# A change to a kernel

A Trainium2 kernel in raw Bass. Each change is traced through the code before it is run; then its result is given, and at the end why.

## The inputs

From the reference program:

~~~python
D_MODEL = 1024
BATCH = 1
SEQ = 512
DEPTH = 1
CTX_LEN = 256
GRID_W = 64
D_MIX = D_MODEL
D_ATTN = D_MIX // 2
D_CONV = D_MIX - D_ATTN
HEAD_DIM = 64
N_Q_HEADS = D_ATTN // HEAD_DIM
N_KV_HEADS = 2
GROUP = N_Q_HEADS // N_KV_HEADS
ROPE_AXIS_DIM = HEAD_DIM // 2
ROPE_THETA = 10000.0
Q_BLOCK = 128
CONV_WIDTH = 31
CONV_PAD = (CONV_WIDTH - 1) // 2
EPS = 1e-6
Q_LO, Q_HI = 0, D_ATTN
K_LO, K_HI = Q_HI, Q_HI + N_KV_HEADS * HEAD_DIM
V_LO, V_HI = K_HI, K_HI + N_KV_HEADS * HEAD_DIM
ZA_LO, ZA_HI = V_HI, V_HI + D_ATTN
GLU_LO, GLU_HI = ZA_HI, ZA_HI + 2 * D_CONV
ZC_LO, ZC_HI = GLU_HI, GLU_HI + D_CONV
D_IN = ZC_HI
N_MIXERS = 2
MIX_WIDTH = 3 * D_MODEL // 4
MEM_WIDTH = D_MODEL - MIX_WIDTH
MEM_HEADS = 4
MEM_HEAD_DIM = MEM_WIDTH // MEM_HEADS
MEM_TOKENS = 256
RWKV_HEADS = MIX_WIDTH // HEAD_DIM
DECAY_LORA = 64
ICLR_LORA = 64
GATE_LORA = 128
RWKV_COLS = 3 * MIX_WIDTH + DECAY_LORA + ICLR_LORA + GATE_LORA
RWKV_IN = RWKV_COLS + MEM_WIDTH
D_FF = 4 * D_MODEL
def setup_inputs(seed=0):
    out = dict(first_inputs(seed))
    for name, value in second_inputs(seed + 1).items():
        if name != "x":
            out[name + "_2"] = value
    return out
def setup_inputs(seed=0):
    import zlib
    import numpy as np
    out = dict(_drawn_inputs(seed))
    spreads = {}
    factors = {'ctx': 3.117,
     'b_mod': 2.964,
     'q_norm_w': 8.0,
     'k_norm_w': 8.0,
     'conv_b': 7.034,
     'conv_ln_w': 3.613,
     'conv_ln_b': 8.0,
     'b_pw': 5.864,
     'mem_norm_g_2': 8.0,
     'mem_q_norm_g_2': 8.0,
     'mem_k_norm_g_2': 8.0,
     'rw_w2_2': 4.837,
     'rw_a0_2': 3.578,
     'rw_k_k_2': 11.239,
     'rw_lnx_g_2': 11.696,
     'rw_lnx_b_2': 55.264,
     'norm_ffn_g_2': 3.637,
     'rw_r_k_2': 3.107}
    for name, (base, spread) in spreads.items():
        noise = np.random.default_rng([zlib.crc32(name.encode()), seed]).standard_normal(out[name].shape)
        drawn = base * np.exp(spread * noise) if base else spread * noise
        out[name] = jnp.asarray(drawn.astype(out[name].dtype))
    for name, factor in factors.items():
        out[name] = (out[name] * factor).astype(out[name].dtype)
    return out
~~~

## The kernel

This version passes the check below. Parts that the changes do not touch are left out, as marked.

~~~python
from contextlib import ExitStack
import numpy as np
import concourse.bass as bass
from concourse import mybir
F32 = mybir.dt.float32
F32R = mybir.dt.float32r
ALU = mybir.AluOpType
ACT = mybir.ActivationFunctionType
AX = mybir.AxisListType.X
P = 128
D = 1024
DK = D // P
S = 512
SC = 256
SM = 256
DH = 64
NQ = 4
CK = 4
TAPS = 31
PAD = (TAPS - 1) // 2
SKEYS = SC + S
KT = SKEYS // P
MT = SM // P
NP = 6
C = 64
NC = S // C
G = 4
NG = NC // G
LEVELS = (2, 4, 8, 16, 32)
FF = 4096 // P
HALVES = 2
FH_TILES = FF // HALVES
# ... lines 33 to 40 left out
RING = 6
SBUF_AT, SBUF_WORDS = 4128, 57344
UNITS = NQ * 2 * (S // P)
# ... lines 44 to 50 stand in the diff
       ("g_mix", 8), ("g_ffn", 8), ("g_mem", 8), ("mqn", 1), ("mkn", 1), ("cc", 16)]
AT = {}
# ... lines 53 to 68 left out
BLOCKS = (["kmem0", "kmem1"]
# ... lines 70 to 75 left out
          + [f"mix{m}" for m in range(DK)]
          + [n for h in range(HALVES)
# ... lines 78 to 85 stand in the diff
assert len(BESIDE_CHAIN) == NC - 1
def beside_level(p, b):
# ... lines 88 to 93 stand in the diff
        o.extend((n, 1, None) for n in names)
# ... lines 95 to 104 stand in the diff
        if i < UNITS:
            o.append((f"s{i}", 2, pair % 3 * 2))
            pair += 1
        if 0 <= i - AHEAD < UNITS:
# ... lines 109 to 115 stand in the diff
    add(*(f"out{m}" for m in range(DK)), "h1_sum", "wdad", "gd", "qm0", "hs8", "qm1", "hs9")
    single = 0
# ... lines 118 to 151 left out
def psum_plan():
    last, count, at, plan = [None] * 8, [0] * 8, 0, {}
    for name, n, pinned in psum_order():
        here = at % 8 if pinned is None else pinned
        count[here] += 1
        before = []
# ... lines 158 to 163 left out
        at = here + n
    return plan
def last_product(block):
# ... lines 167 to 173 stand in the diff
    with ExitStack() as ctx:
        room = [SBUF_AT]
# ... lines 176 to 183 left out
        def over(name, base, at, *shape):
            return nc.alloc_sbuf_tensor_at(name, list(shape), F32R, offset=4 * (placed[base] + at))
        def sem(name):
            return ctx.enter_context(nc.semaphore(name))
        ring = sb("ring", P, RING, D)
        X = sb("residual", P, DK, S)
        U = sb("normed", P, DK, S)
        CAT = sb("mixed", P, DK, S)
# ... lines 192 to 197 left out
        HS = sb("head_squares", P, 2, S)
        HR = sb("head_rstd", P, 2, S)
        RS = sb("rstd", P, 2, S)
        QW = sb("weighted", P, S)
        T12 = sb("t1_t2", P, 2, S)
        T1, T2 = T12[:, 0, :], T12[:, 1, :]
        MOD = sb("mod_cols", P, 3, DK, 2)
        SMALLT = sb("small_temps", P, 256)
        WORKW = 22656
        work = sb("work", P, WORKW)
# ... lines 208 to 217 left out
        SQ = region(0, DK, S)
        CV = region(4 * S, CK, S)
        MEM = region(8 * S, DK, SM)
        CTX = region(12 * S, DK, SC)
        PR = region(8 * S, AHEAD + 1, SKEYS)
        PT = region(8 * S + (AHEAD + 1) * SKEYS, 2, SKEYS)
        at = 16 * S
        GLU = region(at, CK, S + 2 * PAD); at += CK * (S + 2 * PAD)
        QZ = region(at, 2, NQ, S); at += 2 * NQ * S
        KTT = region(at, SKEYS); at += SKEYS
        VT = region(at, KT, P); at += SKEYS
        ZC = region(at, CK, S); at += CK * S
        ZA = region(at, NQ, S); at += NQ * S
        CT = region(at, S); at += S
        MODROW = [T12[:].rearrange("p a b -> p (a b)"), region(at, D)]
        at = 0
# ... lines 234 to 248 left out
        MPT = region(half + 6 * S, 2, SM)
# ... lines 250 to 257 stand in the diff
        UH = over("normed_high", "mixed", 0, P, DK, S)
        UL = over("normed_low", "normed", 0, P, DK, S)
        assert half + DK * S <= 2 * FH_TILES * S and 2 * FH_TILES * S + 4 * D <= WORKW
        def col(name, i=0, rows=slice(0, P)):
            return SV[rows, AT[name] + i:AT[name] + i + 1]
        def cols(name, i, n):
            return SV[:, AT[name] + i:AT[name] + i + n]
        def tab(name):
            return TB[:, TAT[name][0]:TAT[name][0] + TAT[name][1]]
# ... lines 267 to 277 left out
        slot = [sem(f"slot_loaded{i}") for i in range(RING)]
# ... lines 279 to 281 left out
        squares, rstd, normed = sem("squares_ready"), sem("rstd_ready"), sem("normed_ready")
        res_squares = sem("residual_squares_ready")
# ... lines 284 to 287 left out
        head_sq, head_rs = sem("head_squares_ready"), sem("head_rstd_ready")
        q_ready, k_ready = sem("q_ready"), sem("k_ready")
        zeroed = sem("zeroed")
        negmax, probs_scaled, pt_used = sem("negmax_ready"), sem("probs_scaled"), sem("row_sums")
        conv_out, conv_sq, conv_rs, conv_ln, conv_act = map(
            sem, ("conv_out", "conv_squares", "conv_rstd", "conv_normed", "conv_act"))
        partial = sem("shift_partial")
        low_used = sem("tanh_placed")
        scan_done, exps_done = sem("log_decays_ready"), sem("decays_ready")
        kk_sq, kk_rs, bonus_in = sem("kk_squares"), sem("kk_rstd"), sem("bonus_in")
        bd_ready, v_ready = sem("a_b_blocks_ready"), sem("v_blocks_ready")
        k_blocks, r_ready, key_step, gn_done = map(sem, ("k_blocks_ready", "r_blocks_ready", "key_step", "gn_done"))
        x_first = sem("inverse_started")
# ... lines 301 to 306 stand in the diff
        act_step, vec_step = sem("act_step"), sem("vec_step")
        def bank(name, w=None, rows=slice(0, P)):
            b, n, _, _ = plan[name]
            return psum[rows, b * S:b * S + (w or n * S)]
        def bank4(name):
            return bank(name).rearrange("p (g t) -> p g t", g=G)
        def is_full(name):
# ... lines 314 to 323 stand in the diff
            firsts = [n for n in SPLIT if n.startswith("down") and not n.endswith(f"_{DOWN_BLOCKS - 1}")]
            return half_used, firsts.index(name) + 1
        def full_inc(ins, name):
            ins.then_inc(full[plan[name][0]], 1)
        def free_inc(ins, name):
            ins.then_inc(free[plan[name][0]], 1)
# ... lines 330 to 336 left out
        for n, (name, frees, _) in enumerate(sigmoids):
# ... lines 338 to 342 left out
        head_at = {name: n for n, (name, _) in enumerate(heads)}
        block = ctx.enter_context(nc.Block())
        @block.sync
        def _(sp):
# ... lines 347 to 349 left out
            sp.dma_start(CTX, ctxT).then_inc(ctx_in, 16)
            mod_seen = 0
            for b, name in enumerate(BLOCKS):
                if b == 2:
# ... lines 354 to 360 stand in the diff
                        sp.wait_ge(mod_block_used, mod_seen)
                    else:
                        sp.wait_ge(*is_full(before))
                sp.dma_start(ring[:, b % RING, :], weights[b]).then_inc(slot[b % RING], 16)
            for m in range(DK):
                sp.wait_ge(*is_free(f"down{HALVES - 1}_{m}"))
                sp.dma_start(outT[:, m, :], X[:, m, :]).then_inc(out_stored, 16)
            sp.wait_ge(out_stored, 16 * DK)
        @block.gpsimd
        def _(pool):
            pool.memset(GLU, 0.0).then_inc(zeroed, 1)
            pool.memset(QZ, 0.0).then_inc(zeroed, 1)
            pool.wait_ge(*is_free(f"out{DK - 1}"))
            pool.memset(TZ, 0.0).then_inc(zeroed, 1)
            pool.memset(QMZ, 0.0).then_inc(zeroed, 1)
            pool.wait_ge(*is_full("h1_sum"))
            for z in (ABD, BBD, KBD, RBD[0], VBD, H[0][:, 0, :]):
                pool.memset(z, 0.0).then_inc(zeroed, 1)
            pool.wait_ge(*is_full("mo1"))
            pool.memset(RBD[1], 0.0).then_inc(zeroed, 1)
            pool.wait_ge(zeroed, 11)
            for p in range(NP):
                pool.wait_ge(bonus_in, p + 1)
                pool.wait_ge(exps_done, p + 1)
                if p:
                    pool.wait_ge(*is_full(f"mrk_{p - 1}_{NG - 1}"))
# ... lines 387 to 391 left out
        def _(pe):
            order = iter(psum_order())
            def take(name, w=None, rows=slice(0, P)):
                assert next(order)[0] == name, name
                for before in plan[name][3]:
                    pe.wait_ge(*is_free(before))
                return bank(name, w, rows)
# ... lines 399 to 402 left out
            def sum_over(name, src, n, w, each=None):
                out = take(name, w)
                for k in range(n):
                    if each:
                        pe.wait_ge(each[0], each[1] + k)
                    last = pe.matmul(out, tab("ones"), src(k), start=k == 0, stop=k == n - 1)
                full_inc(last, name)
            def project(block_name, name, src, w=S, each=None):
                wt = loaded(block_name)
                out = take(name, w)
                for k in range(DK):
                    if each:
# ... lines 415 to 420 stand in the diff
                pe.wait_ge(head_sq, n + 1)
                one(f"hs{n}", tab("heads"), HS[:, n % 2, 0:w], w)
            def rotate(n, name):
                pe.wait_ge(*is_free(name))
                one(f"rot{n}", tab("rot"), QW[:])
            def modulation(g):
                lo, hi = take(f"{g}_lo", rows=slice(0, 2)), take(f"{g}_hi", rows=slice(0, 2))
                for k in range(DK):
                    wt = loaded(f"{g}{k}")
# ... lines 430 to 461 left out
            for t in range(MT):
                for k in range(DK):
                    last = pe.matmul(out[:, t * SM:(t + 1) * SM], MEM[:, k, t * P:(t + 1) * P],
                                     wts[k // 4][:, (k % 4) * SM:(k % 4 + 1) * SM],
# ... lines 466 to 498 stand in the diff
                    last = pe.transpose(out[:, t * P:(t + 1) * P], src[:, t * P:(t + 1) * P], tab("ident"))
                full_inc(last, name)
            def beside_attention(i):
# ... lines 502 to 504 left out
                if name == "cmean":
                    pe.wait_ge(conv_out, CK)
# ... lines 507 to 523 left out
            for i in range(UNITS + AHEAD + 1):
# ... lines 525 to 537 left out
                if v >= 0:
# ... lines 539 to 542 left out
                    for t in range(KT):
                        last = pe.matmul(o[h * DH:(h + 1) * DH, qt * P:(qt + 1) * P],
                                         VT[:, t, h * DH:(h + 1) * DH],
# ... lines 546 to 556 stand in the diff
                project(f"qm{i}", f"qm{i}", lambda k: U[:, k, :])
                head_sums(8 + i)
            pe.wait_ge(*is_free("kmem1"))
            pe.wait_ge(*is_free("vmem"))
# ... lines 561 to 719 left out
                    kk_sum(p + 2)
# ... lines 721 to 742 stand in the diff
            sum_over("h2_sum", lambda k: SQ2[:, k, :], DK, S, each=(res_squares, 1 + DK))
            for h in range(HALVES):
                for m in range(h * FH_TILES, (h + 1) * FH_TILES):
                    full_inc(split_product(f"up{m}", take(f"up{m}"), lambda k: UH[:, k, :], lambda k: UL[:, k, :],
                                           each=normed_tile if m == 0 else None), f"up{m}")
# ... lines 748 to 759 left out
        def _(act):
# ... lines 761 to 770 left out
            def sigmoid(name, src, out=None, bias=0.0, scale=-1.0, rows=slice(0, P)):
                n, exp_done = sig_at[name]
                e = SG[rows, n % 2, :]
                if n >= 2 and sigmoids[n - 2][2] is not None:
                    act.wait_ge(*sigmoids[n - 2][2])
                act.activation(e, src, ACT.Exp, bias=bias, scale=scale).then_inc(exp_done[0], 1)
                act.wait_ge(sig_den, n + 1)
# ... lines 778 to 783 stand in the diff
                if weight is not None:
# ... lines 785 to 790 stand in the diff
            def copy_out(name, out, w=None, before=None):
                act.wait_ge(*is_full(name))
                free_inc(act.activation(out, bank(name, w) if len(out.shape) == 2 else bank4(name), ACT.Copy), name)
            act.preload_act_table_set("natural_log_exp_and_others")
            act.wait_ge(mem_in, 16)
            act.activation(SQ[:, :, 0:SM], MEM, ACT.Square).then_inc(squares, 1)
# ... lines 797 to 811 left out
            def modulation_rows(g, rows):
                for i, h in enumerate(("lo", "hi")):
                    act.wait_ge(*is_full(f"{g}_{h}"))
                    free_inc(act.activation(rows[0:2, i * S:(i + 1) * S], bank(f"{g}_{h}", S, slice(0, 2)),
                                            ACT.Copy), f"{g}_{h}")
# ... lines 817 to 835 stand in the diff
                    act.wait_ge(*is_full(f"{t_name}{i - n}"))
                free_inc(act.activation(probs[:, i % n, :], bank(f"{s_name}{i}", w), ACT.Exp,
                                        bias=NEGMAX[:, i % 4:i % 4 + 1], scale=DH ** -0.5,
                                        accum_out=ROWSUM[:, i % 4:i % 4 + 1]), f"{s_name}{i}")
            act.wait_ge(q_ready, NQ)
            modulation_rows("gate", MODROW[0])
            for i in range(UNITS + AHEAD):
                if i < UNITS:
# ... lines 844 to 860 stand in the diff
                act.activation(out, bank(name), ACT.Copy, scale=MU1[:, n:n + 1]).then_inc(partial, 1)
# ... lines 862 to 934 left out
            def mixed_high(k):
                act.activation(CATH[:, k, :], CAT[:, k, :], ACT.Copy).then_inc(cat_high, 1)
            act.wait_ge(*is_full(f"mrk_{NP - 1}_{NG - 1}"))
            for k in CAT_ORDER[:-1]:
                act.wait_ge(*(is_free(f"gg_{k}") if k < NP else is_free(f"mo{k - NP}")))
# ... lines 940 to 958 stand in the diff
                    act.activation(SQ2[:, m, :], X[:, m, :], ACT.Square).then_inc(res_squares, 1)
                    if m == DK - 1:
                        rms("h2_sum", RS[:, 1, :], S, 1.0 / D, EPS, rstd)
                        for k in range(DK):
                            act.wait_ge(normed, 3 + 2 * DK + k)
                            act.activation(UH[:, k, :], U[:, k, :], ACT.Copy).then_inc(u_high, 1)
# ... lines 965 to 976 left out
        def _(vec):
# ... lines 978 to 982 left out
            def scaled_product(out, a, scalar, b, op=ALU.mult):
                return vec.scalar_tensor_tensor(out=out, in0=a, scalar=scalar, in1=b, op0=op, op1=ALU.mult)
            def scaled_sum(out, a, scalar, b, op=ALU.mult):
                return vec.scalar_tensor_tensor(out=out, in0=a, scalar=scalar, in1=b, op0=op, op1=ALU.add)
            def denominator(name, rows=slice(0, P)):
                n, exp_done = sig_at[name]
                vec.wait_ge(*exp_done)
                e = SG[rows, n % 2, :]
                vec.tensor_scalar(e, e, SIG_MOST, 1.0, ALU.min, ALU.add).then_inc(sig_den, 1)
            def sigmoid_of(name, rows=slice(0, P)):
                n, _ = sig_at[name]
                vec.wait_ge(sig_out, n + 1)
                return SG[rows, n % 2, :]
# ... lines 996 to 1023 left out
            modulation_columns("shift", 0, "b_shift")
            modulation_columns("scale", 1, "b_scale")
# ... lines 1026 to 1034 stand in the diff
            ins.then_inc(normed, 1)
            vec.wait_ge(zeroed, 1)
            def glu(i):
                denominator(f"g{i}")
                s = sigmoid_of(f"g{i}")
                vec.wait_ge(*is_full(f"a{i}"))
                free_inc(vec.tensor_tensor(GLU[:, i, PAD:PAD + S], bank(f"a{i}"), s, ALU.mult), f"a{i}")
            def convolve(i, lo, hi):
                vec.wait_ge(*is_free(f"a{i}"))
                sums = (CV[:, i, :], CT)
                for t in range(lo, hi):
                    w = col("conv_w", i * TAPS + t)
                    src = GLU[:, i, t:t + S]
                    if t == 1 and i:
                        vec.wait_ge(conv_out, i)
                    if t >= 2:
                        vec.wait_ge(vec_step, steps[0] - 1)
                    if t == 0:
                        ins = vec.tensor_scalar(sums[0], src, w, col("conv_b", i), ALU.mult, ALU.add)
                    elif t == 1:
                        ins = vec.tensor_scalar(sums[1], src, w, None, ALU.mult)
                    else:
                        ins = scaled_sum(sums[t % 2], src, w, sums[t % 2])
                    ins.then_inc(vec_step, 1)
                    steps[0] += 1
# ... lines 1060 to 1074 stand in the diff
                free_inc(vec.tensor_tensor(T2, bank(f"rot{n}"), tab("sin"), ALU.mult), f"rot{n}")
# ... lines 1076 to 1103 stand in the diff
                link(vec.tensor_reduce(ROWMAX[:, one], bank(f"{s_name}{i}", w), AX, ALU.max))
                vec.tensor_scalar(NEGMAX[:, one], ROWMAX[:, one], -DH ** -0.5, None, ALU.mult).then_inc(negmax, 1)
# ... lines 1106 to 1115 left out
            for i in range(UNITS + 1):
                if i < UNITS:
                    row_max(i, "s", SKEYS)
                if i:
# ... lines 1120 to 1156 stand in the diff
                return scaled_sum(out[:, 1:S], bank(name)[:, 0:S - 1], col("mu", m), out[:, 1:S])
            free_inc(shift_end("wdad", 1, MU_WDAD, T1), "wdad")
            vec.wait_ge(*is_free("wdad"))
            vec.wait_ge(zeroed, 3)
# ... lines 1161 to 1251 left out
            def mixed_low(n):
                k = CAT_ORDER[n]
# ... lines 1254 to 1264 stand in the diff
                running_sums(p)
                pair_input(p, "k")
# ... lines 1267 to 1281 left out
                    free_inc(vec.tensor_tensor(NT[g], bank4(f"nt_{p}_{g}"), tab4("before"), ALU.mult), f"nt_{p}_{g}")
# ... lines 1283 to 1286 left out
                    vec.tensor_tensor(XN[g], XN[g], tab4("ident"), ALU.add).then_inc(x_first, 1)
# ... lines 1288 to 1322 left out
                    free_inc(vec.tensor_tensor(GT[g], bank4(f"gt_{p}_{g}"), tab4("ident"), ALU.add), f"gt_{p}_{g}")
# ... lines 1324 to 1364 left out
                    blocks_r(p + 2)
# ... lines 1366 to 1385 stand in the diff
                    vec.wait_ge(h_high, m + 1)
# ... lines 1387 to 1405 left out
    rot = np.zeros((P, P), np.float32)
# ... lines 1407 to 1429 left out
def kernel(**inputs):
# ... lines 1431 to 1438 left out
    A_AT = ZA_AT + DA
    G_AT, ZC_AT = A_AT + CK * P, A_AT + 2 * CK * P
    MW = NP * P
# ... lines 1442 to 1492 left out
        at = (A_AT if name[0] == "a" else G_AT) + int(name[1]) * P
# ... lines 1494 to 1504 left out
    vec = {
        "norm_w": columns(a["norm_w"][0]), "b_shift": columns(b_mod[0:D]), "b_scale": columns(b_mod[D:2 * D]),
        "b_gate": columns(b_mod[2 * D:]), "qn": columns(two([a["q_norm_w"][0]] * 2)),
        "kn": columns(two([a["k_norm_w"][0]] * 2)), "conv_b": columns(a["conv_b"][0]),
        "ln_w": columns(a["conv_ln_w"][0]), "ln_b": columns(a["conv_ln_b"][0]), "b_pw": columns(a["b_pw"][0]),
        "conv_w": conv_w.T.reshape(CK, P, TAPS).transpose(1, 0, 2).reshape(P, -1),
# ... lines 1511 to 1530 left out
~~~

## The check

Each version is built for the chip and then run in the instruction-level simulator with its race detector on. The run must end, and the outputs must be finite and agree with the reference within bounds. A version can fail by a data race, a semaphore race, a deadlock, NaN or inf, wrong values, a read of memory that it has not written, or a refusal by the build. The simulator fills memory that was never written with NaN and refuses most reads of bytes that still belong to an earlier tile. The race detector takes semaphore waits and drains, with what follows from them, as order. Queue order serves between TensorE's matmuls and transposes, except in the row-tile case below; on another engine it does not order a compute instruction's write after an earlier compute instruction's read, whatever the distance. It also counts as data races, when nothing orders them, two engines on one PSUM bank and 32-partition quadrant, reads included; two matmuls from different row tiles of one tiling mode into one bank and quadrant; and two Pool instructions in which different Q7 cores both read or both write the same 16 partitions, the cores being counted from each operand's start partition. A wait on an engine's compute instruction covers its earlier compute instructions. Most reads of SBUF or PSUM bytes last written under another tensor's name are refused, padding included.

## Change 1, to the kernel above

~~~diff
--- before.py
+++ after.py
@@ -44,7 +44,8 @@
 MUNITS = 2 * 2 * (S // P)
 AHEAD = 2
 MAHEAD = 3
-BESIDE_ATTENTION = {3: "gate_t", 4: "cmean", 6: "cvar", 20: "pw0", 21: "pw1", 22: "pw2", 23: "pw3"}
+IN_TAPS = [0] + [5] * 8 + [9, 6, 2, 2, 2, 1, 3, 4, 4, 4, 4, 3, 3]
+BESIDE_ATTENTION = {3: "gate_t", 8: "cmean", 13: "cvar", 22: "pw0", 23: "pw1", 24: "pw2", 25: "pw3"}
 VEC = [("norm_w", 8), ("b_shift", 8), ("b_scale", 8), ("b_gate", 8), ("qn", 1), ("kn", 1),
        ("conv_b", 4), ("ln_w", 4), ("ln_b", 4), ("b_pw", 4), ("conv_w", 4 * TAPS), ("mu", 20),
        ("w0", 6), ("a0", 6), ("k_k", 6), ("k_a", 6), ("r_k", 6), ("lnx_g", 6), ("lnx_b", 6),
@@ -78,8 +79,10 @@
              for n in ([f"up{m}" for m in range(h * FH_TILES, (h + 1) * FH_TILES)]
                        + [f"down{h}_{m}_{b}" for m in range(DK) for b in range(DOWN_BLOCKS)])])
 BLOCK_AT = {n: i for i, n in enumerate(BLOCKS)}
-SPLIT = [n for n in BLOCKS if n.startswith(("mix", "up", "down"))]
+IN_BLOCKS = BLOCKS[BLOCK_AT["a0"]:BLOCK_AT["gate0"]]
+SPLIT = IN_BLOCKS + [n for n in BLOCKS if n.startswith(("out", "mix", "up", "down"))]
 SPLIT_AT = {n: i for i, n in enumerate(SPLIT)}
+OUT_ORDER = (4, 5, 6, 7, 0, 1, 2, 3)
 CAT_ORDER = (0, 1, 2, 3, 6, 7, 4, 5)
 BESIDE_CHAIN = [[("k", 0, 2)], [("k", 2, 4)], [("k", 4, 6)], [("k", 6, DK)], [("r", 0, 1)], [("r", 1, 4)],
                 [("r", 4, DK)]]
@@ -88,6 +91,7 @@
     last = {LEVELS[0]: ["gm"], LEVELS[1]: ["gv"], LEVELS[3]: ["gg"]}.get(b, []) if p else []
     following = {LEVELS[1]: ["v"], LEVELS[3]: ["bon"]}.get(b, []) if p + 1 < NP else []
     return [f"{x}_{p - 1}" for x in last] + [f"{x}_{p + 1}" for x in following]
+QZ_BLOCKS = [f"q{j}" for j in range(NQ)] + [f"zc{i}" for i in range(CK)] + [f"za{j}" for j in range(NQ)]
 def psum_order():
     o = [(n, 1, None) for n in ("mem_sum", "ctx_sum", "x_sum", "kmem0", "kmem1", "hs0", "hs1")]
     def add(*names):
@@ -95,10 +99,13 @@
     add("shift_lo", "shift_hi", "scale_lo", "scale_hi", "shift_t", "vmem", "scale_t")
     for i in range(CK):
         add(f"a{i}", f"g{i}")
-    add("kx", "kc", "hs2", "rot0", "hs3", "v_lo", "v_hi")
-    for j in range(NQ):
-        add(f"q{j}", f"hs{4 + j}", f"rot{1 + j}")
-    add(*(f"zc{i}" for i in range(CK)), *(f"za{j}" for j in range(NQ)))
+    add("kx", "kc", "hs2", "rot0", "hs3", "vx", "v_lo")
+    for n, x in enumerate(QZ_BLOCKS):
+        add(x)
+        if n == 0:
+            add("v_hi")
+        elif n <= NQ:
+            add(f"hs{3 + n}", f"rot{n}")
     add("gate_lo", "gate_hi")
     pair = 0
     for i in range(UNITS + AHEAD + 1):
@@ -109,7 +116,7 @@
             o.append((f"pt{i - AHEAD}", 2, pair % 3 * 2))
             pair += 1
         if i in BESIDE_ATTENTION:
-            o.append((BESIDE_ATTENTION[i], 1, 7))
+            o.append((BESIDE_ATTENTION[i], 1, 6 if BESIDE_ATTENTION[i] == "cvar" else 7))
         v = i - AHEAD - 1
         if v >= 0 and v % 8 == 0:
             o.append((f"o{v // 8}", 1, 6 + v // 8 % 2))
@@ -167,7 +174,7 @@
     for g in ("shift", "scale", "gate"):
         if block.startswith(g):
             return f"{g}_hi" if block.endswith(str(DK - 1)) else None
-    return {"vmem0": "vmem", "vmem1": "vmem", "k": "kc", "v": "v_hi", "pw0": "pw1",
+    return {"vmem0": "vmem", "vmem1": "vmem", "k": "kc", "v": "v_lo", "pw0": "pw1",
             "pw1": "pw3"}.get(block, block)
 def build(nc, small, tables, xT, ctxT, memT, weights, outT):
     plan = psum_plan()
@@ -250,8 +257,15 @@
         CATH = over("mixed_high", "work", 0, P, DK, S)
         CATL = over("mixed_low", "work", DK * S, P, DK, S)
         SQ2 = region(half, DK, S)
-        WH = over("weights_high", "work", 2 * FH_TILES * S, P, 2, D)
-        WL = over("weights_low", "work", 2 * FH_TILES * S + 2 * D, P, 2, D)
+        WH = [over("in_weights_high", "work", 0, P, 2, D)]
+        WL = [over("in_weights_low", "work", DK * S, P, 2, D)]
+        WH.append(over("out_weights_high", "work", 0, P, 2, D))
+        WL.append(over("out_weights_low", "work", 16 * S, P, 2, D))
+        WH.append(over("weights_high", "work", 2 * FH_TILES * S, P, 2, D))
+        WL.append(over("weights_low", "work", 2 * FH_TILES * S + 2 * D, P, 2, D))
+        OUTH = over("gated_high", "normed", 0, P, DK, S)
+        OUTL = over("gated_low", "work", DK * S, P, DK, S)
+        SQ1 = QZ.rearrange("p a b c -> p (a b) c")
         FS = region(0, FH_TILES, S)
         FL = over("hidden_low", "work", 0, P, FH_TILES, S)
         FH = over("hidden_high", "work", FH_TILES * S, P, FH_TILES, S)
@@ -301,6 +315,7 @@
         gn_sq, gn_rs = sem("gn_squares"), sem("gn_rstd")
         w_high, w_low, half_used = map(sem, ("weights_high_ready", "weights_low_ready", "first_down_block_used"))
         cat_high, cat_low = sem("mixed_high_ready"), sem("mixed_low_ready")
+        out_high, out_low = sem("gated_high_ready"), sem("gated_low_ready")
         u_high, u_low = sem("normed_high_ready"), sem("normed_low_ready")
         h_relu, h_high, h_low = map(sem, ("hidden_relu", "hidden_high_ready", "hidden_low_ready"))
         out_stored = sem("out_stored")
@@ -314,10 +329,12 @@
             return full[plan[name][0]], plan[name][2]
         def is_free(name):
             return free[plan[name][0]], plan[name][2]
+        def group(q):
+            return 0 if q < SPLIT_AT["out0"] else 1 if q < SPLIT_AT["mix0"] else 2
         def split_used(q):
             name = SPLIT[q]
             if not name.startswith("down"):
-                return is_full(name)
+                return is_full({"k": "kx", "v": "vx"}.get(name, name))
             product, b = name.rsplit("_", 1)
             if int(b) == DOWN_BLOCKS - 1:
                 return is_full(product)
@@ -354,7 +371,7 @@
                     sp.dma_start(X[:], xT).then_inc(x_in, 16)
                 if b >= RING:
                     before = last_product(BLOCKS[b - RING])
-                    if before in SPLIT_AT:
+                    if before in SPLIT_AT and BLOCKS[b - RING] not in ("k", "v"):
                         sp.wait_ge(w_low, SPLIT_AT[before] + 1)
                     elif before is None:
                         mod_seen += 1
@@ -415,6 +432,21 @@
                         pe.wait_ge(each[0], each[1] + k)
                     last = pe.matmul(out, wt[:, k * P:(k + 1) * P], src(k), start=k == 0, stop=k == DK - 1)
                 full_inc(last, name)
+            def split_product(block_name, out, high, low, order=range(DK), first=True, last=True, each=None):
+                q = SPLIT_AT[block_name]
+                pe.wait_ge(w_high, q + 1)
+                pe.wait_ge(w_low, q + 1)
+                for n, k in enumerate(order):
+                    if each:
+                        each(n, k)
+                    wh, wl = (w[group(q)][:, q % 2, k * P:(k + 1) * P] for w in (WH, WL))
+                    pe.matmul(out, wh, high(k), start=first and n == 0, stop=False)
+                    pe.matmul(out, wh, low(k), start=False, stop=False)
+                    ins = pe.matmul(out, wl, high(k), start=False, stop=last and n == DK - 1)
+                return ins
+            def in_product(block_name, name, each=None):
+                full_inc(split_product(block_name, take(name), lambda k: UH[:, k, :], lambda k: UL[:, k, :],
+                                       each=each), name)
             def one(name, stationary, moving, w=S):
                 full_inc(pe.matmul(take(name, w), stationary, moving, start=True, stop=True), name)
             def head_sums(n, w=S):
@@ -466,33 +498,36 @@
                                      start=k == 0, stop=k == DK - 1)
             full_inc(last, "vmem")
             modulation_turn("scale", MODROW[1])
+            def modulated_tile(n, k):
+                pe.wait_ge(u_low, n + 1)
             for i in range(CK):
-                project(f"a{i}", f"a{i}", lambda k: U[:, k, :], each=(normed, 2) if i == 0 else None)
-                project(f"g{i}", f"g{i}", lambda k: U[:, k, :])
-            project("k", "kx", lambda k: U[:, k, :])
+                in_product(f"a{i}", f"a{i}", each=modulated_tile if i == 0 else None)
+                in_product(f"g{i}", f"g{i}")
+            in_product("k", "kx")
             pe.wait_ge(normed, 2 + DK)
             project("k", "kc", lambda k: CTX[:, k, :], SC)
             head_sums(2)
             rotate(0, "kx")
             head_sums(3, SC)
+            in_product("v", "vx")
             wt = loaded("v")
-            for name, tiles in (("v_lo", range(4)), ("v_hi", range(4, KT))):
-                out = take(name, len(tiles) * P)
-                for n, t in enumerate(tiles):
-                    for k in range(DK):
-                        src = (CTX[:, k, t * P:(t + 1) * P] if t < SC // P
-                               else U[:, k, (t - SC // P) * P:(t - SC // P + 1) * P])
-                        last = pe.matmul(out[:, n * P:(n + 1) * P], src, wt[:, k * P:(k + 1) * P],
-                                         start=k == 0, stop=k == DK - 1)
-                full_inc(last, name)
-            for j in range(NQ):
-                project(f"q{j}", f"q{j}", lambda k: U[:, k, :])
-                head_sums(4 + j)
-                rotate(1 + j, f"q{j}")
-            for i in range(CK):
-                project(f"zc{i}", f"zc{i}", lambda k: U[:, k, :])
-            for j in range(NQ):
-                project(f"za{j}", f"za{j}", lambda k: U[:, k, :])
+            out = take("v_lo", SC)
+            for t in range(SC // P):
+                for k in range(DK):
+                    last = pe.matmul(out[:, t * P:(t + 1) * P], CTX[:, k, t * P:(t + 1) * P],
+                                     wt[:, k * P:(k + 1) * P], start=k == 0, stop=k == DK - 1)
+            full_inc(last, "v_lo")
+            for n, x in enumerate(QZ_BLOCKS):
+                in_product(x, x)
+                if n == 0:
+                    pe.wait_ge(*is_free("vx"))
+                    out = take("v_hi")
+                    for t in range(S // P):
+                        last = pe.transpose(out[:, t * P:(t + 1) * P], RS[:, 0, t * P:(t + 1) * P], tab("ident"))
+                    full_inc(last, "v_hi")
+                elif n <= NQ:
+                    head_sums(3 + n)
+                    rotate(n, f"q{n - 1}")
             def turn(name, tiles, src):
                 out = take(name, tiles * P)
                 for t in range(tiles):
@@ -546,11 +581,12 @@
                                          PT[:, v % 2, t * P:(t + 1) * P], start=t == 0, stop=t == KT - 1)
                     if v % 8 == 7:
                         full_inc(last, f"o{j}")
-            pe.wait_ge(*is_free(f"o{NQ - 1}"))
-            pe.wait_ge(*is_free(f"pw{CK - 1}"))
+            def gated_tile(n, k):
+                pe.wait_ge(out_low, n + 1)
             for m in range(DK):
-                project(f"out{m}", f"out{m}", lambda k: CAT[:, k, :])
-            sum_over("h1_sum", lambda k: SQ[:, k, :], DK, S, each=(res_squares, 1))
+                full_inc(split_product(f"out{m}", take(f"out{m}"), lambda k: OUTH[:, k, :], lambda k: OUTL[:, k, :],
+                                       order=OUT_ORDER, each=gated_tile if m == 0 else None), f"out{m}")
+            sum_over("h1_sum", lambda k: SQ1[:, k, :], DK, S, each=(res_squares, 1))
             project("wdad", "wdad", lambda k: U[:, k, :], each=(normed, 3 + DK))
             project("gd", "gd", lambda k: U[:, k, :])
             for i in range(2):
@@ -721,22 +757,10 @@
             gn_mean(NP - 1)
             gn_square(NP - 1)
             gate_low_rank(NP - 1)
-            def split_product(block_name, out, high, low, order=range(DK), first=True, last=True, each=None):
-                q = SPLIT_AT[block_name]
-                pe.wait_ge(w_high, q + 1)
-                pe.wait_ge(w_low, q + 1)
-                for n, k in enumerate(order):
-                    if each:
-                        each(n, k)
-                    wh, wl = (w[:, q % 2, k * P:(k + 1) * P] for w in (WH, WL))
-                    pe.matmul(out, wh, high(k), start=first and n == 0, stop=False)
-                    pe.matmul(out, wh, low(k), start=False, stop=False)
-                    ins = pe.matmul(out, wl, high(k), start=False, stop=last and n == DK - 1)
-                return ins
             def mixed_tile(n, k):
                 pe.wait_ge(cat_low, n + 1)
             def normed_tile(n, k):
-                pe.wait_ge(u_low, n + 1)
+                pe.wait_ge(u_low, DK + n + 1)
             for m in range(DK):
                 full_inc(split_product(f"mix{m}", take(f"mix{m}"), lambda k: CATH[:, k, :], lambda k: CATL[:, k, :],
                                        order=CAT_ORDER, each=mixed_tile if m == 0 else None), f"mix{m}")
@@ -778,6 +802,9 @@
                 link(act.activation(e, e, ACT.Ln))
                 act.activation(e if out is None else out, e, ACT.Exp, scale=-1.0).then_inc(sig_out, 1)
             def head_norm(name, w=S, weight=None, rot_before=None):
+                head_squares(name, w, weight, rot_before)
+                head_rstd(name, w)
+            def head_squares(name, w=S, weight=None, rot_before=None):
                 n = head_at[name]
                 act.wait_ge(*is_full(name))
                 act.activation(HS[:, n % 2, 0:w], bank(name, w), ACT.Square).then_inc(head_sq, 1)
@@ -785,6 +812,8 @@
                     if rot_before is not None:
                         act.wait_ge(*is_free(rot_before))
                     free_inc(act.activation(QW[:, 0:w], bank(name, w), ACT.Copy, scale=weight), name)
+            def head_rstd(name, w=S):
+                n = head_at[name]
                 if n >= 2:
                     act.wait_ge(*heads[n - 2][1])
                 rms(f"hs{n}", HR[:, n % 2, 0:w], w, 1.0 / DH, EPS, head_rs)
@@ -817,19 +846,46 @@
             modulation_rows("shift", MODROW[0])
             modulation_rows("scale", MODROW[1])
             copy_out("vmem", VMEM.rearrange("p a b -> p (a b)"))
-            for i in range(CK):
-                act.wait_ge(*is_full(f"g{i}"))
-                sigmoid(f"g{i}", bank(f"g{i}"))
-            head_norm("kx", weight=col("kn"))
-            head_norm("kc", SC)
-            flat = VT.rearrange("p a b -> p (a b)")
-            copy_out("v_lo", flat[:, 0:4 * P], 4 * P)
-            copy_out("v_hi", flat[:, 4 * P:SKEYS], SKEYS - 4 * P)
-            for j in range(NQ):
-                head_norm(f"q{j}", weight=col("qn"), rot_before=f"rot{j}")
-            for name in [f"zc{i}" for i in range(CK)] + [f"za{j}" for j in range(NQ)]:
-                act.wait_ge(*is_full(name))
-                sigmoid(name, bank(name))
+            def weights_high(q):
+                first = group(q) != group(q - 2)
+                if not first:
+                    act.wait_ge(*split_used(q - 2))
+                elif group(q) == 0:
+                    act.wait_ge(*is_full("x_sum"))
+                elif group(q) == 1:
+                    act.wait_ge(*is_full("cvar"))
+                else:
+                    act.wait_ge(*is_full(f"y_{NP - 1}_{NG - 1}"))
+                b = BLOCK_AT[SPLIT[q]]
+                act.wait_ge(slot[b % RING], 16 * (b // RING + 1))
+                act.activation(WH[group(q)][:, q % 2, :], ring[:, b % RING, :], ACT.Copy).then_inc(w_high, 1)
+            weights_high(0)
+            weights_high(1)
+            for k in range(DK):
+                act.wait_ge(normed, 2 + k)
+                act.activation(UH[:, k, :], U[:, k, :], ACT.Copy).then_inc(u_high, 1)
+            for n, x in enumerate(IN_BLOCKS):
+                if n + 2 < len(IN_BLOCKS):
+                    weights_high(n + 2)
+                if x[0] == "g":
+                    act.wait_ge(*is_full(x))
+                    sigmoid(x, bank(x))
+                if x == "k":
+                    head_norm("kx", weight=col("kn"))
+                    head_norm("kc", SC)
+                if x == "v":
+                    copy_out("vx", RS[:, 0, :])
+                    flat = VT.rearrange("p a b -> p (a b)")
+                    copy_out("v_lo", flat[:, 0:SC], SC)
+                if x == "q0":
+                    copy_out("v_hi", flat[:, SC:SKEYS], S)
+                if x[0] == "q":
+                    head_squares(x, weight=col("qn"), rot_before=f"rot{x[1]}")
+                if n > SPLIT_AT["q0"] and n <= SPLIT_AT["q0"] + NQ:
+                    head_rstd(IN_BLOCKS[n - 1])
+                if x[0] == "z":
+                    act.wait_ge(*is_full(x))
+                    sigmoid(x, bank(x))
             def exp_scores(i, base, s_name, t_name, probs, n, w):
                 act.wait_ge(negmax, base + i + 1)
                 if i >= n:
@@ -844,17 +900,24 @@
                     exp_scores(i, 0, "s", "pt", PR, AHEAD + 1, SKEYS)
                 if i >= AHEAD:
                     copy_out(f"pt{i - AHEAD}", PT[:, i % 2, :], SKEYS)
-                if i == 5:
+                if i == 9:
                     act.wait_ge(*is_free("cmean"))
                     act.activation(SQ[:, 0:CK, :], CV, ACT.Square).then_inc(conv_sq, 1)
-                if i == 7:
+                if i == 14:
                     rms("cvar", RS[:, 1, :], S, 1.0 / (CK * P), EPS, conv_rs)
-                if 12 <= i < 12 + CK:
-                    act.wait_ge(conv_ln, i - 11)
-                    sigmoid(f"conv{i - 12}", CV[:, i - 12, :])
+                if 17 <= i < 17 + CK:
+                    act.wait_ge(conv_ln, i - 16)
+                    sigmoid(f"conv{i - 17}", CV[:, i - 17, :])
+            weights_high(SPLIT_AT["out0"])
+            weights_high(SPLIT_AT["out0"] + 1)
+            for k in OUT_ORDER:
+                act.wait_ge(*is_free(f"o{k}" if k < NQ else f"pw{k - NQ}"))
+                act.activation(OUTH[:, k, :], CAT[:, k, :], ACT.Copy).then_inc(out_high, 1)
             for m in range(DK):
+                if m + 2 < DK:
+                    weights_high(SPLIT_AT["out0"] + m + 2)
                 act.wait_ge(*is_free(f"out{m}"))
-                act.activation(SQ[:, m, :], X[:, m, :], ACT.Square).then_inc(res_squares, 1)
+                act.activation(SQ1[:, m, :], X[:, m, :], ACT.Square).then_inc(res_squares, 1)
             rms("h1_sum", RS[:, 0, :], S, 1.0 / D, EPS, rstd)
             def shift_start(name, n, out):
                 act.wait_ge(*is_full(name))
@@ -940,19 +1003,11 @@
                 mixed_high(k)
             gn_squares(NP - 1)
             gn_rstd(NP - 1)
-            def weights_high(q):
-                if q >= 2:
-                    act.wait_ge(*split_used(q - 2))
-                else:
-                    act.wait_ge(*is_full(f"y_{NP - 1}_{NG - 1}"))
-                b = BLOCK_AT[SPLIT[q]]
-                act.wait_ge(slot[b % RING], 16 * (b // RING + 1))
-                act.activation(WH[:, q % 2, :], ring[:, b % RING, :], ACT.Copy).then_inc(w_high, 1)
-            weights_high(0)
+            weights_high(SPLIT_AT["mix0"])
             act.wait_ge(*is_free(f"gg_{NP - 1}"))
             mixed_high(CAT_ORDER[-1])
-            for q in range(len(SPLIT)):
-                name = SPLIT[q - 1] if q else ""
+            for q in range(SPLIT_AT["mix0"], len(SPLIT)):
+                name = SPLIT[q - 1]
                 if name.startswith("mix"):
                     m = int(name[3:])
                     act.wait_ge(*is_free(name))
@@ -1026,9 +1081,23 @@
             vec.wait_ge(*is_free("scale_t"))
             link(scaled_product(MOD[:, 1], MOD[:, 1], 1.0,
                                 cols("norm_w", 0, DK)[:, :, None].to_broadcast([P, DK, 2]), ALU.add))
-            for k in range(DK):
-                vec.tensor_scalar(U[:, k, :], U[:, k, :], MOD[:, 1, k, 0:1], MOD[:, 0, k, 0:1], ALU.mult, ALU.add
-                                  ).then_inc(normed, 1)
+            def weights_low(q):
+                b = BLOCK_AT[SPLIT[q]]
+                vec.wait_ge(w_high, q + 1)
+                vec.tensor_tensor(WL[group(q)][:, q % 2, :], ring[:, b % RING, :],
+                                  WH[group(q)][:, q % 2, :].bitcast(F32), ALU.subtract).then_inc(w_low, 1)
+            def normed_low(n, k):
+                vec.wait_ge(u_high, n * DK + k + 1)
+                vec.tensor_tensor(UL[:, k, :], U[:, k, :], UH[:, k, :].bitcast(F32), ALU.subtract).then_inc(u_low, 1)
+            vec.wait_ge(*is_full("vmem"))
+            weights_low(0)
+            for k in range(DK + 1):
+                if k < DK:
+                    vec.tensor_scalar(U[:, k, :], U[:, k, :], MOD[:, 1, k, 0:1], MOD[:, 0, k, 0:1], ALU.mult,
+                                      ALU.add).then_inc(normed, 1)
+                if k:
+                    normed_low(0, k - 1)
+            weights_low(1)
             for k in range(DK):
                 ins = vec.tensor_scalar(CTX[:, k, :], CTX[:, k, :], MOD[:, 1, k, 1:2], MOD[:, 0, k, 1:2],
                                         ALU.mult, ALU.add)
@@ -1060,15 +1129,6 @@
                 if hi == TAPS:
                     vec.wait_ge(vec_step, steps[0])
                     vec.tensor_tensor(CV[:, i, :], CV[:, i, :], CT, ALU.add).then_inc(conv_out, 1)
-            glu(0)
-            convolve(0, 0, 20)
-            glu(1)
-            convolve(0, 20, TAPS)
-            convolve(1, 0, 10)
-            glu(2)
-            convolve(1, 10, 25)
-            glu(3)
-            convolve(1, 25, TAPS)
             def rotary(n, rs):
                 link(vec.tensor_tensor(T1, QW[:], tab("cos"), ALU.mult))
                 vec.wait_ge(*is_full(f"rot{n}"))
@@ -1076,28 +1136,41 @@
                 vec.wait_ge(*is_free(f"rot{n}"))
                 link(vec.tensor_tensor(T1, T1, T2, ALU.add))
                 vec.wait_ge(head_rs, rs + 1)
-            vec.wait_ge(*is_free("kx"))
-            rotary(0, 2)
-            vec.tensor_tensor(KTT[:, SC:SKEYS], T1, HR[:, 0, :], ALU.mult).then_inc(k_ready, 1)
-            vec.wait_ge(head_rs, 4)
-            free_inc(scaled_product(KTT[:, 0:SC], bank("kc", SC), col("kn"), HR[:, 1, 0:SC]), "kc")
-            vec.wait_ge(zeroed, 2)
-            convolve(2, 0, 14)
-            for j in range(NQ):
+            def queries(j):
                 vec.wait_ge(*((q_ready, j) if j else (k_ready, 1)))
                 vec.wait_ge(*is_free(f"q{j}"))
                 rotary(1 + j, 4 + j)
                 vec.tensor_tensor(QZ[0:DH, 0, j, :], T1[0:DH, :], HR[0:DH, j % 2, :], ALU.mult)
                 vec.tensor_tensor(QZ[DH:P, 1, j, :], T1[DH:P, :], HR[DH:P, j % 2, :], ALU.mult).then_inc(q_ready, 1)
-                convolve(2, 14 + 4 * j, min(18 + 4 * j, 30))
-            convolve(2, 30, TAPS)
-            for z, out, n in (("zc", ZC, CK), ("za", ZA, NQ)):
-                for i in range(n):
-                    at = i if z == "zc" else CK + i
-                    convolve(3, 4 * at, min(4 * at + 4, TAPS))
-                    denominator(f"{z}{i}")
-                    s = sigmoid_of(f"{z}{i}")
-                    free_inc(vec.tensor_tensor(out[:, i, :], bank(f"{z}{i}"), s, ALU.mult), f"{z}{i}")
+            taps = 0
+            for n, x in enumerate(IN_BLOCKS):
+                if n + 2 < len(IN_BLOCKS):
+                    weights_low(n + 2)
+                if x[0] == "g":
+                    glu(int(x[1]))
+                if x == "k":
+                    vec.wait_ge(*is_free("kx"))
+                    rotary(0, 2)
+                    vec.tensor_tensor(KTT[:, SC:SKEYS], T1, HR[:, 0, :], ALU.mult).then_inc(k_ready, 1)
+                    vec.wait_ge(head_rs, 4)
+                    free_inc(scaled_product(KTT[:, 0:SC], bank("kc", SC), col("kn"), HR[:, 1, 0:SC]), "kc")
+                    vec.wait_ge(zeroed, 2)
+                if n > SPLIT_AT["q0"] and n <= SPLIT_AT["q0"] + NQ:
+                    queries(int(IN_BLOCKS[n - 1][1]))
+                if x[0] == "z":
+                    denominator(x)
+                    s = sigmoid_of(x)
+                    out = ZC if x[1] == "c" else ZA
+                    free_inc(vec.tensor_tensor(out[:, int(x[2]), :], bank(x), s, ALU.mult), x)
+                more = min(IN_TAPS[n], CK * TAPS - taps)
+                while more:
+                    lo = taps % TAPS
+                    hi = min(lo + more, TAPS)
+                    convolve(taps // TAPS, lo, hi)
+                    taps += hi - lo
+                    more -= hi - lo
+            convolve(2, taps - 2 * TAPS, TAPS)
+            convolve(3, 0, TAPS - 2 * 8)
             def row_max(i, s_name, w):
                 vec.wait_ge(*is_full(f"{s_name}{i}"))
                 one = slice(i % 4, i % 4 + 1)
@@ -1120,37 +1193,51 @@
                     divide(i - 1, "s", PR, AHEAD + 1)
                 if i >= 8 + AHEAD + 1 and (i - AHEAD - 1) % 8 == 0:
                     gated_heads((i - AHEAD - 1) // 8 - 1)
+                if i < 8:
+                    convolve(3, TAPS - 2 * (8 - i), TAPS - 2 * (7 - i))
                 if i == 4:
                     modulation_columns("gate", 2, "b_gate")
-                if i == 5:
+                if i == 9:
                     vec.wait_ge(*is_full("cmean"))
                     for n in range(CK):
                         ins = scaled_sum(CV[:, n, :], bank("cmean"), -1.0 / (CK * P), CV[:, n, :])
                     free_inc(ins, "cmean")
-                if 8 <= i < 8 + CK:
-                    n = i - 8
+                if 15 <= i < 15 + CK:
+                    n = i - 15
                     vec.wait_ge(conv_rs, 1)
                     link(scaled_product(CV[:, n, :], CV[:, n, :], col("ln_w", n), RS[:, 1, :]))
                     vec.tensor_scalar(CV[:, n, :], CV[:, n, :], col("ln_b", n), None, ALU.add).then_inc(conv_ln, 1)
-                if 13 <= i < 13 + CK:
-                    n = i - 13
+                if 17 <= i < 17 + CK:
+                    n = i - 17
                     denominator(f"conv{n}")
                     s = sigmoid_of(f"conv{n}")
                     vec.tensor_tensor(CV[:, n, :], CV[:, n, :], s, ALU.mult).then_inc(conv_act, 1)
-                if 21 <= i < 21 + CK:
-                    n = i - 21
+                if 23 <= i < 23 + CK:
+                    n = i - 23
                     vec.wait_ge(*is_full(f"pw{n}"))
                     free_inc(scaled_product(CAT[:, NQ + n, :], bank(f"pw{n}"), col("b_pw", n), ZC[:, n, :], ALU.add),
                              f"pw{n}")
             gated_heads(NQ - 1)
+            vec.wait_ge(conv_out, CK)
+            weights_low(SPLIT_AT["out0"])
+            for n, k in enumerate(OUT_ORDER):
+                vec.wait_ge(out_high, n + 1)
+                vec.tensor_tensor(OUTL[:, k, :], CAT[:, k, :], OUTH[:, k, :].bitcast(F32), ALU.subtract
+                                  ).then_inc(out_low, 1)
+            weights_low(SPLIT_AT["out0"] + 1)
             vec.wait_ge(*is_free("gate_t"))
             for m in range(DK):
+                if m + 2 < DK:
+                    weights_low(SPLIT_AT["out0"] + m + 2)
                 vec.wait_ge(*is_full(f"out{m}"))
                 free_inc(scaled_sum(X[:, m, :], bank(f"out{m}"), MOD[:, 2, m, 0:1], X[:, m, :]), f"out{m}")
-            def normalise(n, row, gain):
+            def normalise(n, row, gain, behind=None):
                 vec.wait_ge(rstd, n)
-                for k in range(DK):
-                    scaled_product(U[:, k, :], X[:, k, :], col(gain, k), RS[:, row, :]).then_inc(normed, 1)
+                for k in range(DK + 1):
+                    if k < DK:
+                        scaled_product(U[:, k, :], X[:, k, :], col(gain, k), RS[:, row, :]).then_inc(normed, 1)
+                    if k and behind:
+                        behind(k - 1)
             normalise(4, 0, "g_mix")
             def shift_end(name, n, m, out):
                 vec.wait_ge(partial, n)
@@ -1254,11 +1341,6 @@
                 vec.wait_ge(cat_high, n + 1)
                 vec.tensor_tensor(CATL[:, k, :], CAT[:, k, :], CATH[:, k, :].bitcast(F32), ALU.subtract
                                   ).then_inc(cat_low, 1)
-            def weights_low(q):
-                b = BLOCK_AT[SPLIT[q]]
-                vec.wait_ge(w_high, q + 1)
-                vec.tensor_tensor(WL[:, q % 2, :], ring[:, b % RING, :], WH[:, q % 2, :].bitcast(F32), ALU.subtract
-                                  ).then_inc(w_low, 1)
             for p in range(2):
                 denominator(f"w_{p}")
                 denominator(f"A_{p}")
@@ -1366,20 +1448,16 @@
             gn_centre(NP - 1)
             gn_finish(NP - 1)
             gate(NP - 1)
-            weights_low(0)
+            weights_low(SPLIT_AT["mix0"])
             mixed_low(DK - 1)
-            for q in range(len(SPLIT) + 1):
-                name = SPLIT[q - 1] if q else ""
+            for q in range(SPLIT_AT["mix0"], len(SPLIT) + 1):
+                name = SPLIT[q - 1]
                 if name.startswith("mix"):
                     m = int(name[3:])
                     vec.wait_ge(*is_full(name))
                     free_inc(vec.tensor_tensor(X[:, m, :], bank(name), X[:, m, :], ALU.add), name)
                     if m == DK - 1:
-                        normalise(5, 1, "g_ffn")
-                        for k in range(DK):
-                            vec.wait_ge(u_high, k + 1)
-                            vec.tensor_tensor(UL[:, k, :], U[:, k, :], UH[:, k, :].bitcast(F32), ALU.subtract
-                                              ).then_inc(u_low, 1)
+                        normalise(5, 1, "g_ffn", lambda k: normed_low(1, k))
                 if name.startswith("up"):
                     m = int(name[2:])
                     t = m % FH_TILES
~~~

### Trace

1. Hunks in order.
- IN_TAPS is added; cmean, cvar and pw move inside attention.
- SPLIT now begins with IN_BLOCKS, then out, mix, up, down. OUT_ORDER and QZ_BLOCKS are added.
- PSUM order: vx is new, v_hi moves after q0, hs/rot trail by one block, cvar goes to bank 6.
- last_product("v") becomes v_lo.
- WH/WL become three pairs in `work`. OUTH lies over `normed`, OUTL over `work`, SQ1 over QZ.
- Semaphores out_high and out_low; `group(q)`; split_used maps k and v to kx and vx.
- SP ring waits; PE in_product, vx transposes and split out products.
- ACT: head_norm is cut in two, weights_high moves to the front, loops over IN_BLOCKS.
- VEC: weights_low and normed_low move to the front, new convolution schedule, `normalise` with `behind`.

2. Tap schedule. IN_TAPS has 1+8+13 = 22 entries, matching 8 a/g, k, v, 4 q, 4 zc and 4 za. Its sum is 40+47 = 87. Then `convolve(2, taps - 2 * TAPS, TAPS)` covers taps 25 to 30 and `convolve(3, 0, TAPS - 2 * 8)` covers 0 to 14. Trips i=0..7 cover 15 to 30 in pairs, ending at 29..31. Every tap appears once, and each GLU row is written before its first tap (conv 1 starts in trip n=7, after glu(1)).

3. Attention banks. Does cvar on bank 6 collide with an output? o0 uses bank 6 for v=0..7, that is i=3..10, and gated_heads(0) runs at VEC i=11. cvar comes at i=13, ACT's rms reads it at i=14, and o2 takes bank 6 at i=19. On bank 7, cmean is at i=8 and is freed at VEC i=9, o1 runs i=11..18, pw0..pw3 are at 22..25 and are freed at VEC 23..26, and o3 starts at 27. The order holds.

4. Values from vx. in_product gives V^T as [128, 512]; ACT copies it to RS[:, 0, :], and PE waits `is_free("vx")` before transposing four 128-column blocks into v_hi. The copy to `flat[:, SC:SKEYS]` is 512 words and v_lo's is 256, matching 768. ACT had waited for normed, which covers VEC's earlier reads of RS row 0.

5. Overlays by words. WH[0] is 0..2047 over SQ, WL[0] is 4096..6143 over MEM, WL[1] is 8192..10239 inside GLU (8192..10359), and OUTL is 4096..8191 over PR/PT. WL[0] follows `vec.wait_ge(*is_full("vmem"))`, and WL[1] follows `vec.wait_ge(conv_out, CK)`. WH[0] is meant to follow full x_sum, so the code that chooses that wait needs execution.

6. weights_high(0) by hand. The lines are
`first = group(q) != group(q - 2)`
`if not first:`
`    act.wait_ge(*split_used(q - 2))`
With q=0, `group(0)` tests 0 < SPLIT_AT["out0"] = 22 and gives 0. `group(-2)` tests -2 < 22 and also gives 0. So first is False and the branch `elif group(q) == 0: act.wait_ge(*is_full("x_sum"))` is not taken. It cannot be taken for q=1 either, since group(-1) is 0, nor for any other q in the group.

7. Is the call split_used(-2) harmless? Python indexes from the end: SPLIT[-2] is a block of the last down product. SPLIT ends with `down1_7_b` for b in range(DOWN_BLOCKS). DOWN_BLOCKS itself is in an omitted line. With 16 hidden tiles of 128 columns and a ring block holding 8 such tiles, it is 2, so the name is down1_7_0. This is not the last block, so the function returns `half_used, firsts.index(name) + 1`, which is half_used >= 16. No exception is raised. For q=1, SPLIT[-1] is the final block and the wait is is_full("down1_7"). Were DOWN_BLOCKS another value, index -2 would still name a block of the kernel's final products, so the conclusion does not hang on it.

8. Who can satisfy half_used >= 16? PE's down products, which are at the end of PE's stream. Before them PE must execute `in_product("a0", "a0", ...)`, whose split_product does `pe.wait_ge(w_high, q + 1)` with q=0. w_high is incremented only by the ACT activation in weights_high, which stands behind the stuck wait on ACT's own queue. The removed version had `if q >= 2:` guarding this index; the new one has nothing in its place.

9. Spread of the stall. VEC's weights_low(0) waits `w_high >= 1` and stops. PE stops at a0. SP issues until the ring blocks it on w_low. Pool waits for is_free("out7"). ACT waits for half_used 16. The cycle is ACT → PE final down → PE a0 → ACT, on every schedule.

10. Group boundaries further on: q=22 has group 1 and group(20)=0, so first is True and the wait is full cvar. q=23 compares with 21, also True; q=24 compares with 22, False, and waits for full out0. q=30 and 31 (mix0, mix1) compare with 28 and 29, True. Only the very first pair goes wrong.

11. SQ1 against Pool. SQ1 is QZ, words 10360..14455, read by h1_sum, while Pool zeroes TZ and QMZ after only `is_free("out7")`. Their placement is in omitted lines, so an overlap stays open. It would arise long after the point of the stall.

12. Could a race be met before the stall? Work ahead of weights_high(0) on ACT is the old prefix. VEC gets past full vmem to the w_high wait without writing WL or U. Nothing printed there is unordered.

13. Forecast: the negative index makes ACT's first weights_high wait for the kernel's last down product, which depends on that same call. This is certain on every schedule and precedes the possible SQ1 overlap. The expected failure is a deadlock, met before a0 is produced.

Verdict before the run: it deadlocks (chance of passing: 2 in 100).

### Result

The version deadlocked.

~~~text
DeadlockException: Deadlock detected!
simulate(): machine quiescent with 28 timeline(s) still parked — deadlock:
  core 0 I-134: parked on SemWait { wait: SyncWait { sync_type: semaphore, id: 171, ant_name: Some("weights_low_ready"), wait_mode: sem_ge_imm, wait_value: Some(1), wait_reg: None }, receive_overhead_ns: 0 }
  core 0 I-411: parked on SemWait { wait: SyncWait { sync_type: semaphore, id: 109, ant_name: Some("psum_free1"), wait_mode: sem_ge_imm, wait_value: Some(8), wait_reg: None }, receive_overhead_ns: 35 }
  core 0 I-601: parked on SemWait { wait: SyncWait { sync_type: semaphore, id: 170, ant_name: Some("weights_high_ready"), wait_mode: sem_ge_imm, wait_value: Some(1), wait_reg: None }, receive_overhead_ns: 12 }
  core 0 I-7359: parked on SemWait { wait: SyncWait { sync_type: semaphore, id: 172, ant_name: Some("first_down_block_used"), wait_mode: sem_ge_imm, wait_value: Some(16), wait_reg: None }, receive_overhead_ns: 4 }
[cut]
~~~

## Trying a fix

Step 6 of the trace found this. I-7359 is parked on `first_down_block_used` >= 16, the wait of step 7; I-601 on `weights_high_ready` >= 1 and I-134 on `weights_low_ready` >= 1 are its dependants. A repair must make `first` true for q = 0 and q = 1.

~~~diff
--- before.py
+++ after.py
@@ -848,5 +848,5 @@
             copy_out("vmem", VMEM.rearrange("p a b -> p (a b)"))
             def weights_high(q):
-                first = group(q) != group(q - 2)
+                first = q < 2 or group(q) != group(q - 2)
                 if not first:
                     act.wait_ge(*split_used(q - 2))
~~~

With `q < 2` in the test, q = 0 and q = 1 wait for full `x_sum`, which PE produces from earlier ACT squares, so `w_high` can rise and the cycle is gone. For later q the test is unchanged. Everything after `a0` now runs for the first time. The main risk is SQ1 over QZ beside the Pool memsets of TZ and QMZ, whose places are not printed; the new ring, PSUM and overlay waits otherwise look ordered, so a pass is more likely. Chance of passing: 77 in 100.

The patched version failed with a data race.

~~~text
RaceCondition: Single-core race (core 0)
WRITE(work_64) without proper synchronization with prior op READ(work_64) which is PE instruction #1363, but this WRITE is only synchronized with PE instructions through #1361.
Prior Instruction I-2191 :  PE Matmult wait:S[residual_squares_ready]>=2 out=[dt.float32@psum_set+1024:[[4096, 128], [1, 512]]] in=[dt.float32@work_64_set+10872:[[22656, 128], [1, 512]], dt.float32@tables_sb_53_set+1792:[[3072, 128], [1, 128]]] start_tensor_calc=False stop_tensor_calc=False tile_size=(128, 128) tile_position=(0, 0) 
Current Instruction I-412 :  PL Memset out=[dt.float32@work_64_set+11264:[[22656, 128], [1, 2048]]] mode=Const constant=0  update:S[zeroed]++1
~~~

### A second try, on top of the first

The run shows the first fault gone: the machine passes `a0` and all the output products. The open point of step 11 now shows. The prior instruction, I-2191, is PE's `h1_sum` matmul behind `residual_squares_ready` >= 2, so k = 1. It reads SQ1 row 1 at 10360 + 512 = 10872 up to 11383. The current one, I-412, is a Pool memset over 11264 to 13311, the one for TZ by its place after the parked wait I-411. They share 120 words, and the memset meets rows 1 to 5 of SQ1. Pool has waited only for `is_free("out7")`, but PE reads the rows afterwards. The line that set SQ1 over QZ set this off. A repair can hold TZ and QMZ back until full `h1_sum`; the wait already stands two lines lower, so moving it up suffices and keeps SQ1 in place.

~~~diff
--- before.py
+++ after.py
@@ -389,7 +389,7 @@
             pool.memset(QZ, 0.0).then_inc(zeroed, 1)
             pool.wait_ge(*is_free(f"out{DK - 1}"))
+            pool.wait_ge(*is_full("h1_sum"))
             pool.memset(TZ, 0.0).then_inc(zeroed, 1)
             pool.memset(QMZ, 0.0).then_inc(zeroed, 1)
-            pool.wait_ge(*is_full("h1_sum"))
             for z in (ABD, BBD, KBD, RBD[0], VBD, H[0][:, 0, :]):
                 pool.memset(z, 0.0).then_inc(zeroed, 1)
~~~

Full `h1_sum` follows all eight reads of SQ1 and, through `res_squares`, ACT's writes, so both memsets are ordered. No cycle arises: `h1_sum` needs nothing from these memsets, and VEC's wait for `zeroed` >= 3 comes after `wdad`, itself later than `h1_sum` on PE. The count of 11 stays. The remaining risk is a further hidden fault in the later overlays or the mix and FFN parts, whose waits are mostly as before. Chance of passing: 83 in 100.

The patched version passed the check.

The runs confirm both cures in the simulator only, as the patched version was not run on a chip. Moving the QMZ memset likely suffices. The try's "the one for TZ by its place after the parked wait I-411" is likely false: I-2191's line prints its wait on the Matmult itself, so I-411 can be the TZ memset carrying the wait and I-412 the next one, QMZ. That guesses at left-out placements. TZ is then perhaps held back further than it needs, since no printed line shows whether it shares words with SQ1.

## Why change 1 failed

A wait whose only increments lie behind it never ends. The rule comes from the code's own queue order, and the removed `if q >= 2:` kept the first two blocks away from an index below zero. A chip would hang too, since the debugging page of the Trainium skill lists unsatisfiable semaphore waits as a cause of hangs.

The second fault has its own rule: a buffer moved onto other words needs every later writer of those words ordered after its last reader. Before the change the squares lay in SQ, words 0 to 4095, clear of the memset that starts at 11264, so Pool's wait for the last output product was enough.

The trace in hindsight. Steps 6 to 8 decided the deadlock, and the message confirms the wait value 16. Recounted and correct: 22 entries summing to 87 taps, QZ at words 10360 to 14455, and mix0 at q=30.

Step 7 rested on a left-out DOWN_BLOCKS, inferred as 2; the value 16 also fits that count. Step 11 left the overlap of TZ and QMZ with SQ1 open, since the placement is left out. The second run showed it as a data race of one Pool memset, likely that of QMZ, with a read of SQ1. The bank and overlay orders of steps 3 and 5 ran in the patched version, which passed.

To carry over. When a guard such as `if q >= 2:` is replaced by a comparison with element q - 2, evaluate it at q=0 and q=1: a negative index in Python silently names the end of the list, and a wait built from it can depend on the kernel's last products. When a buffer moves onto other words, check every later writer of those words against its last reader, even when a deadlock would come first.
